# A change to a kernel

A Trainium2 kernel in raw Bass. Each change is traced through the code before it is run; then its result is given, and at the end why.

## The inputs

From the reference program:

~~~python
D_MODEL = 1024
BATCH = 1
SEQ = 512
DEPTH = 1
DEC_BATCH = 1
DEC_SEQ = 1024
PAST_LEN = 128
GRID_W = 64
N_ATTN_HEADS = 8
HEAD_DIM = 64
ATTN_WIDTH = N_ATTN_HEADS * HEAD_DIM
WIN_ROWS_MAX = 8
WIN_COLS = 16
CONV_WIDTH = D_MODEL - ATTN_WIDTH
CONV_GROUPS = 8
CONV_K = 31
IN_COLS = 3 * ATTN_WIDTH + 2 * CONV_WIDTH
N_EXPERTS = 16
EC_FACTOR = 2
D_EXPERT = 2816
N_MOD = 6
EPS = 1e-6
kernel_name = "hymba_na_conformer_ec_encoder"
_drawn_inputs = setup_inputs
def setup_inputs(seed: int = 0) -> dict:
    key = jax.random.key(seed)
    ks = jax.random.split(key, 24)
    f32 = jnp.float32
    nrm = lambda k, shape, s: (jax.random.normal(k, shape, f32) * s).astype(f32)
    return {
        "x_prompt": nrm(ks[0], (BATCH, SEQ, D_MODEL), 1.0),
        "x_sample": nrm(ks[1], (DEC_BATCH, DEC_SEQ, D_MODEL), 1.0),
        "c_prompt": nrm(ks[2], (BATCH, D_MODEL), 1.0),
        "c_sample": nrm(ks[3], (DEC_BATCH, D_MODEL), 1.0),
        "ada_w": nrm(ks[4], (D_MODEL, N_MOD * D_MODEL), 0.5 * D_MODEL ** -0.5),
        "ada_b": nrm(ks[5], (N_MOD * D_MODEL,), 0.01),
        "norm1_g": 1.0 + nrm(ks[6], (D_MODEL,), 0.01),
        "w_in": nrm(ks[7], (D_MODEL, IN_COLS), D_MODEL ** -0.5),
        "q_norm_g": 1.0 + nrm(ks[8], (HEAD_DIM,), 0.01),
        "k_norm_g": 1.0 + nrm(ks[9], (HEAD_DIM,), 0.01),
        "rpb": nrm(ks[10], (N_ATTN_HEADS, 2 * WIN_ROWS_MAX - 1, 2 * WIN_COLS - 1), 0.1),
        "conv_w": nrm(ks[11], (CONV_K, CONV_WIDTH), CONV_K ** -0.5),
        "conv_b": nrm(ks[12], (CONV_WIDTH,), 0.01),
        "conv_ln_g": 1.0 + nrm(ks[13], (CONV_WIDTH,), 0.01),
        "conv_ln_b": nrm(ks[14], (CONV_WIDTH,), 0.01),
        "w_out": nrm(ks[15], (D_MODEL, D_MODEL), D_MODEL ** -0.5),
        "norm2_g": 1.0 + nrm(ks[16], (D_MODEL,), 0.01),
        "w_router": nrm(ks[17], (D_MODEL, N_EXPERTS), D_MODEL ** -0.5),
        "w_gate": nrm(ks[18], (N_EXPERTS, D_MODEL, D_EXPERT), D_MODEL ** -0.5),
        "w_up": nrm(ks[19], (N_EXPERTS, D_MODEL, D_EXPERT), D_MODEL ** -0.5),
        "w_down": nrm(ks[20], (N_EXPERTS, D_EXPERT, D_MODEL), D_EXPERT ** -0.5),
    }
def setup_inputs(seed=0):
    import zlib
    import numpy as np
    out = dict(_drawn_inputs(seed))
    spreads = {}
    factors = {'ada_b': 6.957,
     'norm1_g': 8.0,
     'q_norm_g': 8.0,
     'k_norm_g': 8.0,
     'rpb': 8.0,
     'conv_b': 8.0,
     'conv_ln_g': 8.0,
     'conv_ln_b': 29.766,
     'norm2_g': 8.0}
    for name, (base, spread) in spreads.items():
        noise = np.random.default_rng([zlib.crc32(name.encode()), seed]).standard_normal(out[name].shape)
        drawn = base * np.exp(spread * noise) if base else spread * noise
        out[name] = jnp.asarray(drawn.astype(out[name].dtype))
    for name, factor in factors.items():
        out[name] = (out[name] * factor).astype(out[name].dtype)
    return out
~~~

## The kernel

This version passes the check below. Parts that the changes do not touch are left out, as marked.

~~~python
import itertools
from contextlib import ExitStack
import numpy as np
import concourse.bass as bass
from concourse import mybir
F32 = mybir.dt.float32
F32R = mybir.dt.float32r
U32 = mybir.dt.uint32
ALU = mybir.AluOpType
ACT = mybir.ActivationFunctionType
AX = mybir.AxisListType
P = 128
D = 1024
KD = D // P
PROMPT, SAMPLE = 512, 1024
TOKENS = PROMPT + SAMPLE
TILES = TOKENS // P
NCH = TOKENS // 512
MODS = 6
# ... lines 20 to 23 left out
GRID_W, WIN_ROWS, WIN_COLS = 64, 8, 16
CONV_K = 31
PAD = CONV_K // 2
EXPERTS, FACTOR, FF = 16, 2, 2816
EPS = 1e-6
CAP_P = FACTOR * PROMPT // EXPERTS
CAP_S = FACTOR * SAMPLE // EXPERTS
CAP = CAP_P + CAP_S
FT = FF // P
CHUNKS = FT // 2
NEG = -1e30
Q_COLS, K_COLS = 16, 32
COL_BLOCKS = GRID_W // Q_COLS
KEY_COL0 = [min(max(Q_COLS * j - WIN_COLS // 2, 0), GRID_W - K_COLS) for j in range(COL_BLOCKS)]
ROW_SETS = [(0, 0, 0, 8, 8, 0), (PROMPT, 0, 0, 12, 16, 256), (PROMPT, 8, 4, 12, 16, 640)]
# ... lines 39 to 51 left out
MIX_ORDER = list(range(PROMPT // P, TILES)) + list(range(PROMPT // P))
CHUNK_ORDER = [MIX_ORDER[4 * n] // 4 for n in range(TILES // 4)]
ROUNDS = CAP_S // 8
EARLY_ROUNDS = (CAP_S - CAP_P) // 8
# ... lines 56 to 140 left out
AHEAD_MODS = 2
PAIRS_K = KD // 2
# ... lines 143 to 167 left out
def front(nc, A, sem, sb, ps, ada_d, rows_of, x_d, qk_d, conv_d, v_d, vw_d,
# ... lines 169 to 178 left out
    index = {job: i for i, (s, job) in enumerate(flat)}
# ... lines 180 to 200 left out
    def gated_by(j):
        return sum(dves[:Z_TILES.index(("value", j)) + 1])
# ... lines 203 to 213 left out
    with ExitStack() as c:
# ... lines 215 to 221 left out
        w_hi = sb(c, "w_hi", [P, 2, KD, P], F32R)
# ... lines 223 to 227 left out
        st = sb(c, "st1", [P, 4, TILES])
# ... lines 229 to 235 left out
        def view(at, *dims):
# ... lines 237 to 239 left out
            flat_view = shared[:, at:at + size]
# ... lines 241 to 250 left out
        at = 6 * TOKENS
        u1, acc1, sg, u0, acc0 = (view(at, UW), view(at + UW, AW), view(at + UW + AW, TOKENS),
                                  view(at + UW + AW + TOKENS, UW), view(at + 2 * UW + AW + TOKENS, AW))
        u, acc = (u0, u1), (acc0, acc1)
        U_P, U_S = 0, PROMPT + 2 * PAD
        A_P, A_S = 0, PROMPT + 2 * PAD
# ... lines 257 to 261 left out
        HALF_K = KD // 2
# ... lines 263 to 268 left out
        def x_turned_at(half):
            return psZ[:, 2 + 3 * half, :].rearrange("p (k q) -> p k q", q=P)
        def kept_at(half, t):
            return xhT[:, HALF_K * half:HALF_K * (half + 1), t * P:(t + 1) * P]
# ... lines 273 to 286 left out
        def split_hi(act, ct):
# ... lines 288 to 290 left out
            act.activation(w_hi[:, ct % 2], w_raw[:, ct % WR], ACT.Copy).then_inc(w_hi_ready, 1)
        def split_lo(dve, ct):
            dve.wait_ge(w_hi_ready, ct + 1)
            dve.tensor_tensor(w_lo[:, ct % 2], w_raw[:, ct % WR], w_hi[:, ct % 2].bitcast(F32),
                              ALU.subtract).then_inc(w_lo_ready, 1)
        def chunk(n):
            return slice(n * 512, (n + 1) * 512)
        def parts(store):
            return 2 if store[1] == "conv" else 2 * COL_BLOCKS if store[1] == "v" and Z_TILES[store[2]][1] < 2 else 1
        def conv_cols(n):
            at = A_P if n == 0 else A_S + (n - 1) * 512
            return slice(at, at + 512)
        def by_block(ap):
            return ap.rearrange("p (r j c) -> p j r c", j=COL_BLOCKS, c=Q_COLS)
        with nc.Block() as block:
# ... lines 306 to 309 left out
            def _(sp):
# ... lines 311 to 317 left out
                def load_aw(i):
                    sp.wait_ge(ada_half, i - PAIRS_K + 1 if i < PAIRS_K + HALF_SLOTS else i - HALF_SLOTS + 1)
                    m, half = divmod(i, 2)
                    sp.dma_start(aw[half_slot(i)], aw_v[:, 4 * half:4 * half + 4, m * D:(m + 1) * D]).then_inc(
# ... lines 322 to 357 left out
                for s in range(NZ + 3):
# ... lines 359 to 361 left out
                    if s == LAST:
                        sp.wait_ge(w_lo_ready, NZ)
                        for w, kind in enumerate("qk"):
                            wait_store(sp, "qk", Z_TILES.index((kind, 0)))
                            sp.dma_start(qk0[:, w, :], qk_d[4 * w]).then_inc(qk_first, 16)
                    if s == LAST + 1:
                        for j in range(2):
                            wait_store(sp, "v", Z_TILES.index(("v", j)))
# ... lines 370 to 412 left out
            def _(pe):
# ... lines 414 to 417 left out
                def turn_x(t):
                    pe.wait_ge(xn_ready, t + 1)
                    for half, kept in enumerate((xT_act, xT_dve)):
                        if t >= 1:
                            pe.wait_ge(kept, t)
                        for k in range(HALF_K):
                            at = (HALF_K * half + k) * P
                            mm = pe.transpose(x_turned_at(half)[:, k, :], xt[:, t, at:at + P], ident[:, :])
# ... lines 426 to 438 left out
                def ada(i):
                    m, half = divmod(i, 2)
                    wait_half(pe, i)
                    if half == 0:
# ... lines 443 to 448 left out
                    for k in range(4):
                        for g in range(CG):
                            mm = pe.matmul(psS[32 * g:32 * g + 32, m % 2, 0:GC], cs[:, 4 * half + k, :],
                                           aw[half_slot(i)][:, k, g * GC:(g + 1) * GC], start=(half == 0 and k == 0),
                                           stop=(half == 1 and k == 3))
# ... lines 454 to 459 left out
                def z_part(s, n, k):
                    bank = psZ[:, 3 * (s % 2) + n, :]
                    pe.matmul(bank, w_hi[:, s % 2, k, :], h_hi[:, k, chunk(n)], start=(k == 0), stop=False)
                    pe.matmul(bank, w_hi[:, s % 2, k, :], h_lo[:, k, chunk(n)], start=False, stop=False)
                    return pe.matmul(bank, w_lo[:, s % 2, k, :], h_hi[:, k, chunk(n)], start=False, stop=(k == KD - 1))
                def side(job):
                    i = index[job]
# ... lines 467 to 497 left out
                def both(k, n):
                    pe.wait_ge(h_lo_ready, H_ORDER.index((k, n)) + 1)
# ... lines 500 to 582 left out
            def _(act):
# ... lines 584 to 593 left out
                def square_x(t):
                    wait_tile(act, t)
                    act.activation(squares, xt[:, t, :], ACT.Square,
                                   accum_out=st[:, 0, t:t + 1]).then_inc(sq_done, 1)
                    act.wait_ge(sq_done, t + 1)
                    act.activation(st[:, 1, t:t + 1], st[:, 0, t:t + 1], ACT.Ln, bias=eps_col[:, :],
                                   scale=1.0 / D).then_inc(lnx_done, 1)
                    act.wait_ge(lnx_done, t + 1)
                    act.activation(st[:, 3, t:t + 1], st[:, 1, t:t + 1], ACT.Exp, scale=-0.5).then_inc(r_done, 1)
# ... lines 603 to 676 left out
                for s in range(NZ + 3):
# ... lines 678 to 687 left out
                    for job in jobs[s]:
                        kind, j, n = job
                        i = index[job]
# ... lines 691 to 708 left out
                    for job in jobs[s]:
                        kind, j, n = job
                        if kind in ("var", "ss"):
                            act.wait_ge(side_act, sum(s_act[:index[job] + 1]))
# ... lines 713 to 729 left out
            def _(pool):
# ... lines 731 to 734 left out
                for at in (U_P, U_P + PAD + PROMPT, U_S, U_S + PAD + SAMPLE):
                    m = pool.memset(u0[:, at:at + PAD], 0.0)
                m.then_inc(pads_set, 1)
                pool.wait_ge(ada_half, HALVES)
                for at in (U_P, U_P + PAD + PROMPT, U_S, U_S + PAD + SAMPLE):
                    m = pool.memset(u1[:, at:at + PAD], 0.0)
# ... lines 741 to 750 left out
            def _(dve):
# ... lines 752 to 758 left out
                def pair_mods(q):
                    dve.wait_ge(ada_turned, q + 1)
                    turned, ks = pair_turned_at(q), slice(2 * q, 2 * q + 2)
# ... lines 762 to 784 left out
                def mod_squares(m):
# ... lines 786 to 790 left out
                    for grp in range(2):
                        if m == 3:
                            last = dve.tensor_copy(modq[:, grp, 0, :], mod_sq[:, :, grp])
                        else:
                            last = dve.scalar_tensor_tensor(out=modq[:, grp, 1, :], in0=mod_sq[:, :, grp], scalar=1.0,
                                                            in1=vecs[:, 2 * KD:3 * KD], op0=ALU.add, op1=ALU.mult)
                    last.then_inc(modq_steps, 1)
                pair_bias = ada_b2[:, 0:AHEAD_MODS, :].rearrange("p m n -> p (m n)")
                def normalise(t):
                    dve.wait_ge(r_done, t + 1)
                    dve.tensor_scalar(xt[:, t, :], xt[:, t, :], st[:, 3, t:t + 1], None, ALU.mult).then_inc(xn_ready, 1)
# ... lines 802 to 804 left out
                def low_part(k, n):
                    i, grp, cols = H_ORDER.index((k, n)) + 1, min(n, 1), chunk(n)
# ... lines 807 to 909 left out
def store_v_window(sp, vw_d, tile, j, row, at, stored):
    first = row * GRID_W + KEY_COL0[j]
    sp.dma_start(vw_d[j].rearrange("(t r c) d -> c r t d", r=2, c=K_COLS)[:, row, :, at * P:(at + 1) * P],
# ... lines 913 to 916 left out
def load_v(sp, v, v_d, j, n0, n1, half, loaded):
    v_rows = v_d.rearrange("(n r c) d -> r c n d", r=4, c=GRID_W)
    cols = slice(half * (WA // 2), (half + 1) * (WA // 2))
# ... lines 920 to 922 left out
def attend(nc, A, sem, sb, ps, store_counts, qk_d, v_d, vw_d, ada_d, conv_d, ident, attn, bias_p, bias_s, qk0, v, conv, wo, mh, ml, gate1, wr, w_raw):
# ... lines 924 to 938 left out
    FIRST = slice(MIX_ORDER[0] * P, (MIX_ORDER[0] + 1) * P)
    with ExitStack() as c:
# ... lines 941 to 959 left out
        def bias_of(h, s, j):
            at, w = ROW_SETS[s][5], ROW_SETS[s][3] * K_COLS
            if h >= 2:
                return bias[:, (h - 2) % 4, PATTERN[j], at:at + w]
            if s == 0:
                return bias_p[:, h, PATTERN[j], :]
            at -= ROW_SETS[1][5]
            return bias_s[:, h, PATTERN[j], at:at + w]
        with nc.Block() as block:
            @block.sync
            def _(sp):
# ... lines 971 to 983 left out
                heads(1, slice(0, TOKENS), qk_loaded[1])
# ... lines 985 to 989 left out
                for t in (2, 3):
                    heads(t, slice(0, TOKENS), qk_loaded[t])
# ... lines 992 to 1001 left out
            def _(pe):
                def scores(i):
                    h, b, s, j = unit(i)
                    t0, qr, kr, rows, _, _ = ROW_SETS[s]
# ... lines 1006 to 1010 left out
                    at = t0 + qr * GRID_W + j * P
                    q = qk[h // 2 % 2][lo:lo + DH, 0, at:at + P]
                    k = qk[h // 2 % 2][lo:lo + DH, 1, t0 + kr * GRID_W:t0 + (kr + rows) * GRID_W].rearrange(
                        "p (r c) -> p r c", c=GRID_W)[:, :, KEY_COL0[j]:KEY_COL0[j] + K_COLS]
                    pe.matmul(psS[:, i % 4, 0:rows * K_COLS], q, k, start=True, stop=True).then_inc(s_done, 1)
# ... lines 1016 to 1025 left out
                def pv(u):
                    h, b, s, j = unit(2 * u)
                    t0, qr, kr, rows, _, _ = ROW_SETS[s]
                    first = V_ROWS.index((t0, kr))
# ... lines 1030 to 1038 left out
                    for m in range(rows // 4):
                        for w in range(2):
                            mm = pe.matmul(psO[w * DH:(w + 1) * DH, u % 2, 0:P],
                                           v[:, (first + m) * COL_BLOCKS + j, (h + w) * DH:(h + w + 1) * DH], pT[:, u % 2, m, w, :],
                                           start=(m == 0), stop=(m == rows // 4 - 1))
# ... lines 1044 to 1103 left out
            def _(act):
# ... lines 1105 to 1111 left out
                def w_hi(k):
                    act.wait_ge(w_loaded[k], 32)
                    act.activation(wo[:, k, 0, :], w_raw[:, k, :], ACT.Copy).then_inc(w_hi_ready, 1)
                for u in range(PAIRS + 2):
# ... lines 1116 to 1121 left out
                    if u >= PAIRS:
                        act.wait_ge(o_done, PAIRS - COL_BLOCKS)
                        w_hi(u - PAIRS)
# ... lines 1125 to 1138 left out
                w_hi(2)
def square_cols(row):
    return row.rearrange("p (q b i) -> p b q i", q=P // 32, i=32)
def top_op(dve, vals, idxu, affT, n, top_v, top_i, top_d):
    r, op = divmod(n, TOP_OPS)
    sl8 = slice(8 * r, 8 * r + 8)
# ... lines 1145 to 1154 left out
def mix(nc, A, sem, sb, ps, rows_of, x_d, y_d, conv_d, xhat_d, ident, eps_col, modv, a2, affT, attn,
# ... lines 1156 to 1172 left out
    with ExitStack() as c:
        w_hi, w_lo = wo[:, :, 0, :], wo[:, :, 1, :]
# ... lines 1175 to 1180 left out
        HALVES = (slice(0, D // 2), slice(D // 2, D))
        HALF_TURNS = KD // 2
        st = small[:, 0:4 * TILES].rearrange("p (a t) -> p a t", t=TILES)
# ... lines 1184 to 1189 left out
        with nc.Block() as block:
# ... lines 1191 to 1220 left out
            def _(pe):
# ... lines 1222 to 1224 left out
                def mix_part(s, n, ks):
                    for k in ks:
                        if s == 0 and n == 0:
                            pe.wait_ge(w_lo_ready, k + 1)
                        for i, (m, w) in enumerate(((mh, w_hi), (mh, w_lo), (ml, w_hi))):
# ... lines 1230 to 1297 left out
            def _(act):
                def split(t):
# ... lines 1300 to 1303 left out
                    at = MIX_ORDER[t] * P
                    act.activation(mh[:, t % 2, 0:4], attn[:, :, at:at + P], ACT.Copy)
                    act.activation(mh[:, t % 2, 4:8], conv[:, t // 4, :, t % 4 * P:(t % 4 + 1) * P], ACT.Copy).then_inc(m_hi, 1)
                act.preload_act_table_set("natural_log_exp_and_others")
                for k in range(3, KD):
                    act.wait_ge(w_loaded[k], 32)
                    act.activation(w_hi[:, k, :], w_raw[:, k, :], ACT.Copy).then_inc(w_hi_ready, 1)
# ... lines 1311 to 1313 left out
                for s in range(TILES + 2):
                    if s >= 2:
                        parts_out(s - 2)
                    if s == TILES:
                        act.wait_ge(x1_ready, TILES + 1)
                        act.activation(tg[:, HALVES[1]], xt[:, LAST % XR, HALVES[1]], ACT.Square,
                                       accum_out=st[:, 0, LAST:LAST + 1]).then_inc(sq_done, 1)
                        act.wait_ge(sq_done, TILES + 1)
                        act.wait_ge(ln_done, TILES)
                        act.activation(st[:, 1, LAST:LAST + 1], st[:, 0, LAST:LAST + 1], ACT.Ln, bias=st[:, 2, 1:2],
                                       scale=1.0 / D).then_inc(ln_done, 1)
                        act.wait_ge(ln_done, TILES + 1)
                        act.activation(st[:, 3, LAST:LAST + 1], st[:, 1, LAST:LAST + 1], ACT.Exp, scale=-0.5).then_inc(r_done, 1)
# ... lines 1327 to 1329 left out
                        act.activation(xh[:, LAST % 2, HALVES[1]], xt[:, LAST % XR, HALVES[1]], ACT.Copy,
                                       scale=st[:, 3, LAST:LAST + 1]).then_inc(xh_last, 1)
                    elif 1 <= s < TILES:
                        t = s - 1
                        act.wait_ge(x1_ready, t + 1)
                        act.activation(tg, xt[:, t % XR, :], ACT.Square,
                                       accum_out=st[:, 0, t:t + 1]).then_inc(sq_done, 1)
                        act.wait_ge(sq_done, t + 1)
                        act.activation(st[:, 1, t:t + 1], st[:, 0, t:t + 1], ACT.Ln, bias=eps_col[:, :],
                                       scale=1.0 / D).then_inc(ln_done, 1)
                        act.wait_ge(ln_done, t + 1)
                        act.activation(st[:, 3, t:t + 1], st[:, 1, t:t + 1], ACT.Exp, scale=-0.5).then_inc(r_done, 1)
# ... lines 1342 to 1360 left out
                    if s == LAST:
                        act.wait_ge(x1_ready, TILES)
                        act.activation(tg[:, HALVES[0]], xt[:, LAST % XR, HALVES[0]], ACT.Square,
                                       accum_out=st[:, 2, 0:1]).then_inc(sq_done, 1)
                        act.wait_ge(sq_done, TILES)
                        act.activation(st[:, 2, 1:2], st[:, 2, 0:1], ACT.Identity, bias=eps_col[:, :], scale=1.0 / D).then_inc(ln_done, 1)
            @block.vector
            def _(dve):
                def split(t):
                    at = MIX_ORDER[t] * P
                    dve.wait_ge(m_hi, t + 2)
                    dve.tensor_tensor(ml[:, t % 2, 0:4], attn[:, :, at:at + P], mh[:, t % 2, 0:4].bitcast(F32),
# ... lines 1373 to 1375 left out
                for k in range(2, KD):
                    dve.wait_ge(w_hi_ready, k + 1)
                    dve.tensor_tensor(w_lo[:, k, :], w_raw[:, k, :], w_hi[:, k, :].bitcast(F32),
# ... lines 1379 to 1384 left out
                def logits_back(t):
# ... lines 1386 to 1388 left out
                    at = 32 * routed_set(MIX_ORDER[t])
                    if t >= 2:
                        dve.wait_ge(aff_t, t - 1)
                    dve.tensor_scalar(af[:, t % 2, at:at + EXPERTS], ex[:, t % 2, :], lg[:, 3, t % 2:t % 2 + 1], None,
                                      ALU.mult).then_inc(aff_ready, 1)
                def keep_affinities(t):
                    at, cols = 32 * routed_set(MIX_ORDER[t]), slice((t % 4) * P, (t % 4 + 1) * P)
                    dve.wait_ge(aff_t, t + 1)
                    out = affT[at:at + EXPERTS, cols] if at or t == LAST else affP[:, cols]
                    dve.tensor_copy(out, psL[at:at + EXPERTS, 1, 0:P]).then_inc(aff_out, 1)
# ... lines 1399 to 1413 left out
                for s in range(1, TILES + 2):
# ... lines 1415 to 1433 left out
                    if s < TILES + 1:
                        t = s - 1
                        cols = slice(0, D) if t < LAST else HALVES[0]
                        dve.wait_ge(r_done, t + 1)
                        if t >= 2:
                            dve.wait_ge(xhT_done, t - 1)
                            dve.wait_ge(xh_stored[t % 2], 16 * (t // 2))
                        dve.tensor_scalar(xh[:, t % 2, cols], xt[:, t % XR, cols], st[:, 3, t:t + 1], None, ALU.mult).then_inc(xh_ready, 1)
                    if s >= 2:
                        logits_back(s - 2)
                    if s == LAST:
                        dve.wait_ge(x_loaded[LAST % XR], 16 * (LAST // XR + 1))
                        dve.wait_ge(sq_done, LAST)
                        last_half(0)
                    top_ops(s, 1)
                    if s + 1 < TILES:
                        split(s + 1)
                    if s == TILES:
                        t = s - 1
                        dve.wait_ge(xhT_done, TILES + 1)
                        dve.wait_ge(logit_done, 2 * t - 3)
                        for k in range(HALF_TURNS, KD):
                            m = dve.tensor_scalar(h2[:, t % 2, k, :], psT[:, k // 4, (k % 4) * P:(k % 4 + 1) * P],
                                                  a2[:, group(MIX_ORDER[t]), k:k + 1], modv[:, group(MIX_ORDER[t]), 2, k:k + 1],
                                                  ALU.mult, ALU.add)
                        m.then_inc(h2_ready, 1)
                    if s >= 2:
                        keep_affinities(s - 2)
                    top_ops(s, 2)
def experts(nc, A, sem, sb, ps, y_d, ada_d, xhat_d, ident, vecs, modq, affT, vals, idxu):
    RING_GU, RING_DN = 3, 3
    HS, DS = 4, 3
    AHEAD, BEHIND = 2, 2
    PARTS = 4
    def part_of(part):
        return range(part * KD // PARTS, (part + 1) * KD // PARTS)
    top_v, top_i, top_d = sem("top_vals"), sem("top_idx"), sem("top_drop")
    idx_f, tT_done, sel_ready = sem("idx_float"), sem("top_turned"), sem("sel_ready")
    flipped, merged = sem("second_half_flipped"), sem("halves_merged")
    gate_loaded = sem("gate2_loaded")
    gu_loaded = [sem(f"w_gu_loaded{i}") for i in range(RING_GU)]
    dn_loaded = [sem(f"w_dn_loaded{i}") for i in range(RING_DN)]
    gu_hi, gu_lo = sem("w_gu_hi"), sem("w_gu_lo")
    dn_hi, dn_lo = sem("w_dn_hi"), sem("w_dn_lo")
    gu_done, dn_done = sem("gate_up_done"), sem("down_done")
    gu_low, gu_sum = sem("gate_up_low"), sem("gate_up_summed")
    silu_done, hid_done, hid_hi, hid_lo = sem("silu_done"), sem("hid_done"), sem("hid_hi"), sem("hid_lo")
    pool_steps = sem("pool_steps")
    idx_now, g_loaded_p, g_loaded_s = sem("idx_now"), sem("gathered_p"), sem("gathered_s")
    xp_rest = sem("xg_p_rest_zeroed")
    x_turned, xs_ready, x_hi, x_lo = sem("x_turned"), sem("xe_staged"), sem("xe_hi"), sem("xe_lo")
    s_sorted = sem("first_s_sorted")
    y_half, y_sent_s, y_sent_p, y_scaled = sem("y_half"), sem("scattered_s"), sem("scattered_p"), sem("y_scaled")
    def last_user(j, ring, count):
        return j - ring if j >= ring else max(range(j % ring, count, ring)) - count
# ... lines 1489 to 1494 stand in the diff
        return i - 5 if 5 <= i < 5 + GROUPS else None
    def staged_in(i):
        return i - 11 if 11 <= i < 11 + KD else None
    with ExitStack() as c:
        raw_gu = sb(c, "raw_gu", [P, RING_GU, 2, 2, KD * P])
        raw_dn = sb(c, "raw_dn", [P, RING_DN, 2, D])
        w_hi = sb(c, "w_gu_hi_part", [P, 2, 2, KD * P], F32R)
        w_lo = sb(c, "w_gu_lo_part", [P, 2, 2, KD * P], F32R)
        d_hi = sb(c, "w_dn_hi_part", [P, DS, D], F32R)
        d_lo = sb(c, "w_dn_lo_part", [P, DS, D], F32R)
        xg = sb(c, "xg", [P, 2 * D])
        xg_s, xg_p = xg[:, 0:D], xg[:, D:2 * D]
        x32 = xg[:, 0:GROUPS * W32].rearrange("p (j d) -> p j d", d=W32)
        xst = sb(c, "xst", [P, KD, CAP])
        spread_to = xst[:, :, :].rearrange("p k t -> p (k t)")[:, 0:SQ * P].rearrange("p (j t) -> p j t", t=P)
        xe = sb(c, "xe", [P, KD, 2, CAP], F32R)
        low = sb(c, "low", [P, 2, 2, CAP])
        gu = sb(c, "gu", [P, 2, 2, CAP])
        sl = sb(c, "sl", [P, 2, CAP])
        hid = sb(c, "hid", [P, 2, CAP])
        hs = sb(c, "hs", [P, HS, 2 * CAP], F32R)
        ye = sb(c, "ye", [P, D])
        yp = sb(c, "yp", [P, D])
        gate2 = sb(c, "gate2", [P, 2, D])
        idxf = sb(c, "idxf", [80, CAP_S])
        flip = sb(c, "flip", [P, P])
        top = sb(c, "top", [P, 2, 80])
        keep = sb(c, "keep", [P, 3, EXPERTS])
        gsel = sb(c, "gsel", [P, 48])
        isel = sb(c, "isel", [P, 48], U32)
        iall = sb(c, "iall", [P, EXPERTS], U32)
        pidx = sb(c, "pidx", [CAP_P, EXPERTS])
        irow = sb(c, "irow", [P, EXPERTS * GROUPS], U32)
        gnow = sb(c, "gnow", [P, 2])
        inow = sb(c, "inow", [P, GROUPS + 2], U32)
        psG = ps(c, "psG", [P, 4, 512])
        psY = ps(c, "psY", [P, 4, 512])
        def e_at(ap, e):
            return ap[bass.ds(e, 1)]
        w_gu = A["w_gu"]
        w_dn = A["w_down"].rearrange("e (c t p) d -> e c p t d", c=CHUNKS, t=2)
        with nc.Block() as block:
            @block.sync
            def _(sp):
                sp.dma_start(flip[:, :], A["flip"]).then_inc(gate_loaded, 16)
                def load_gu(e, ci, first):
                    back = last_user(ci, RING_GU, CHUNKS)
                    if first and ci == RING_GU - 1:
                        sp.wait_ge(g_loaded_p, 16)
                        sp.wait_ge(g_loaded_s, 16)
                    if not (first and back < 0):
# ... lines 1546 to 1548 left out
                def load_dn(e, ci, first):
                    back = last_user(ci, RING_DN, CHUNKS)
                    if not (first and back < 0):
                        sp.wait_ge(dn_lo, (e * CHUNKS + back + 1) * 2)
# ... lines 1553 to 1560 left out
                            for grp in range(2):
                                sp.dma_start(gate2[:, grp, :], ada_d[grp:grp + 1, 5 * D:6 * D].to_broadcast([P, D])).then_inc(
                                    gate_loaded, 16)
                    load_dn(e, CHUNKS - 1, first)
                loads(0, True)
                with sp.Fori(1, EXPERTS) as e:
                    loads(e, False)
            @block.tensor
            def _(pe):
                def fill(count):
                    for _ in range(count):
                        pe.matmul(psY[:, 1, 0:P], ident[:, :], ident[:, :], start=True, stop=True)
                pe.wait_ge(top_v, ROUNDS - 2)
                fill(11)
                pe.wait_ge(top_v, ROUNDS)
                own = slice(CAP_S - CAP_P, CAP_S)
                pe.transpose(psG[:, 0, 0:80], vals[:, :], ident[0:80, 0:80])
                pe.transpose(psG[0:CAP_P, 3, 0:EXPERTS], vals[0:EXPERTS, own], ident[0:EXPERTS, 0:EXPERTS]).then_inc(tT_done, 1)
                fill(4)
                pe.wait_ge(idx_f, 1)
                pe.transpose(psG[:, 1, 0:80], idxf[:, :], ident[0:80, 0:80])
                pe.transpose(psG[0:CAP_P, 3, EXPERTS:2 * EXPERTS], idxf[0:EXPERTS, own],
                             ident[0:EXPERTS, 0:EXPERTS]).then_inc(tT_done, 1)
                pe.wait_ge(gate_loaded, 16)
                fill(1)
                pe.wait_ge(merged, 1)
                pe.matmul(psG[:, 2, 0:2 * EXPERTS], flip[:, :], top[:, :, 64:80], start=True, stop=True).then_inc(flipped, 1)
                fill(5)
                pe.wait_ge(merged, 6)
                pe.wait_ge(xp_rest, 4)
                for j in range(GROUPS):
                    rank = 32 * j % P
                    n, ranks = (P, keep[:, 2, :]) if 32 * j < P else (CAP_P, pidx[:, :])
                    mm = pe.matmul(psY[:, 0, j * EXPERTS:(j + 1) * EXPERTS],
                                   spread_to[0:n, rank // 32, :], ranks, start=True, stop=True)
                mm.then_inc(flipped, 1)
                fill(5)
                pe.wait_ge(sel_ready, 2)
                pe.wait_ge(xp_rest, 3)
                pe.wait_ge(merged, 7)
                fill(2)
                pe.wait_ge(merged, 8)
                for k in range(KD):
                    mm = pe.transpose(psG[:, k // 4, (k % 4) * P:(k % 4 + 1) * P], yp[:, k * P:(k + 1) * P], ident[:, :])
                mm.then_inc(x_turned, HALF)
                for k in range(KD):
                    if k % HALF == 0:
                        pe.wait_ge(s_sorted, k // HALF + 1)
                    mm = pe.transpose(psG[:, 2 + k // 4, (k % 4) * P:(k % 4 + 1) * P], ye[:, k * P:(k + 1) * P], ident[:, :])
                    if k % HALF == HALF - 1:
                        mm.then_inc(x_turned, HALF)
# ... lines 1612 to 1618 stand in the diff
                        pe.wait_ge(x_lo, e + PARTS)
                    if not (first and i < 2):
                        pe.wait_ge(gu_sum, n - 1)
                    parts = PARTS if first and i == 0 else 1
                    for part, m in itertools.product(range(parts), range(2)):
                        if parts == PARTS and m == 0:
                            pe.wait_ge(x_lo, part + 1)
                        pe.wait_ge(gu_lo, 2 * n + m + 1)
                        bank = psG[:, 2 * a + m]
                        for k in range(part * KD // parts, (part + 1) * KD // parts):
                            wh, wl = (w[:, a, m, k * P:(k + 1) * P] for w in (w_hi, w_lo))
                            pe.matmul(bank[:, 0:2 * CAP], wh, xe[:, k, :, :].rearrange("p a b -> p (a b)"), start=(k == 0), stop=False,
# ... lines 1631 to 1641 stand in the diff
                        else:
                            pe.wait_ge(y_scaled, 4 * e)
                    st, en = i == 0, i == FT - 1
                    s_hi, pp, s_lo = (hs[:, i % HS, at * P:(at + 1) * P] for at in range(3))
                    for h in range(2):
                        wh, wl = (w[:, i % DS, h * 512:(h + 1) * 512] for w in (d_hi, d_lo))
# ... lines 1648 to 1665 stand in the diff
            def _(pool):
                def gather_first():
                    pool.wait_ge(sel_ready, 1)
                    pool.indirect_dma_start(out=xg_p[0:CAP_P, :], out_offset=None, in_=xhat_d,
                                            in_offset=bass.IndirectOffsetOnAxis(ap=isel[0:CAP_P, 0:1], axis=0)).then_inc(g_loaded_p, 16)
                    pool.wait_ge(sel_ready, 2)
                    pool.indirect_dma_start(out=xg_s[:, :], out_offset=None, in_=xhat_d,
                                            in_offset=bass.IndirectOffsetOnAxis(ap=iall[:, 0:1], axis=0)).then_inc(g_loaded_s, 16)
                x_parts = xhat_d.rearrange("t (q d) -> (t q) d", q=SQ)
                def gather_groups():
                    for j in range(GROUPS):
                        pool.indirect_dma_start(out=x32[:, j, :], out_offset=None, in_=x_parts,
                                                in_offset=bass.IndirectOffsetOnAxis(ap=inow[:, j:j + 1], axis=0)).then_inc(g_loaded_s, 16)
                def scatter(e):
                    pool.wait_ge(y_scaled, 4 * e + 2)
                    pool.sem_inc(pool_steps)
                    pool.indirect_dma_start(out=y_d[1], out_offset=bass.IndirectOffsetOnAxis(ap=inow[:, GROUPS + 1:GROUPS + 2], axis=0),
                                            in_=ye[:, :], in_offset=None, compute_op=ALU.add).then_inc(y_sent_s, 16)
                    pool.wait_ge(y_scaled, 4 * e + 4)
                    pool.sem_inc(pool_steps)
                    pool.indirect_dma_start(out=y_d[0], out_offset=bass.IndirectOffsetOnAxis(ap=inow[0:CAP_P, GROUPS:GROUPS + 1], axis=0),
                                            in_=yp[0:CAP_P, :], in_offset=None, compute_op=ALU.add).then_inc(y_sent_p, 16)
                    pool.wait_ge(y_sent_s, 16 * (e + 1))
                    pool.wait_ge(y_sent_p, 16 * (e + 1))
                pool.memset(gsel[:, :], 0.0).then_inc(xp_rest, 1)
                pool.wait_ge(xp_rest, 1)
                pool.memset(isel[:, :], 0).then_inc(xp_rest, 1)
                pool.wait_ge(xp_rest, 2)
                pool.memset(yp[CAP_P:P, :], 0.0).then_inc(xp_rest, 1)
                pool.wait_ge(xp_rest, 3)
                pool.tensor_copy(spread_to[:, :, :].rearrange("p j (q t) -> p j q t", t=32),
                                 ident[:, :].rearrange("p (j t) -> p j t", t=32).unsqueeze(2).to_broadcast([P, SQ, SQ, 32])).then_inc(xp_rest, 1)
                pool.wait_ge(xp_rest, 4)
                gather_first()
                pool.wait_ge(merged, 7)
                def expert(e, last):
                    pool.wait_ge(x_turned, GROUPS * e + FIRST_TURNS)
                    pool.tensor_copy(inow[:, GROUPS:GROUPS + 1], isel[:, bass.ds(e, 1)])
                    m = pool.tensor_copy(inow[:, GROUPS + 1:GROUPS + 2], isel[:, bass.ds(e + 32, 1)])
                    if not last:
                        m = pool.tensor_copy(inow[:, 0:GROUPS], irow[:, bass.ds(GROUPS * e + GROUPS, GROUPS)])
                    m.then_inc(idx_now, 1)
                    pool.wait_ge(idx_now, e + 1)
                    pool.sem_inc(pool_steps)
                    if not last:
                        gather_groups()
                    scatter(e)
                with pool.Fori(0, EXPERTS - 1) as e:
                    expert(e, False)
                expert(EXPERTS - 1, True)
            def splits(e, i, last):
                if i + AHEAD < FT:
                    return e, i + AHEAD
                return None if last else (e + 1, i + AHEAD - FT)
            @block.scalar
            def _(act):
                def stage(e, k):
                    if k == 0:
                        act.wait_ge(x_turned, GROUPS * e + FIRST_TURNS)
                    for grp, cols in ((1, slice(0, P)), (0, slice(P, CAP))):
# ... lines 1726 to 1728 left out
                def hi(e, i, m):
# ... lines 1730 to 1734 left out
                    act.activation(w_hi[:, i % 2, m], raw_gu[:, s, m, i % 2], ACT.Copy).then_inc(gu_hi, 1)
                def hi_down(e, i, first):
# ... lines 1737 to 1741 left out
                    back = last_user(i, DS, FT)
                    if not (first and back < 0):
                        act.wait_ge(dn_done, e * FT + back + 1)
                    act.activation(d_hi[:, i % DS], raw_dn[:, s, i % 2], ACT.Copy).then_inc(dn_hi, 1)
                def xsplit(e):
                    act.wait_ge(xs_ready, KD * (e + 1))
                    act.activation(xe[:, :, 0, :], xst[:, :, :], ACT.Copy).then_inc(x_hi, 1)
                def yhalf(e):
                    act.wait_ge(pool_steps, 3 * e + 1)
                    act.wait_ge(dn_done, (e + 1) * FT)
                    act.activation(yp[0:CAP_P, :], psY[CAP_P:P, 2:4, :].rearrange("p a b -> p (a b)"), ACT.Copy).then_inc(y_half, 1)
                def step(e, i, first, last):
                    a = i % 2
                    n = e * FT + i
                    nxt = splits(e, i, last)
                    act.wait_ge(gu_done, n + 1)
                    act.activation(low[:, a], psG[:, 2 * a:2 * a + 2, CAP:2 * CAP], ACT.Copy).then_inc(gu_low, 1)
                    if nxt and i < FT - 1:
                        hi(*nxt, 0)
                    if nxt and i == FT - 1:
                        xsplit(e + 1)
                    act.wait_ge(gu_sum, n + 1)
                    act.activation(sl[:, a, :], gu[:, a, 0, :], ACT.Silu).then_inc(silu_done, 1)
                    if nxt and i < FT - 1:
                        hi(*nxt, 1)
                    if i == FT - 1:
                        hi_down(e, i, first)
                    back = last_user(i, HS, FT)
                    if not (first and back < 0):
                        act.wait_ge(dn_done, e * FT + back + 1)
                    act.wait_ge(hid_done, n + 1)
                    act.activation(hs[:, i % HS, 0:CAP], hid[:, a, :], ACT.Copy).then_inc(hid_hi, 1)
                    if i < FT - 1:
                        hi_down(e, i, first)
                    if staged_in(i) is not None and not last:
                        stage(e + 1, staged_in(i))
                    if nxt and i == FT - 1:
                        hi(*nxt, 0)
                        hi(*nxt, 1)
                def expert(e, first, last):
                    for i in range(FT):
                        if i == 0 and not first:
                            yhalf(e - 1)
                        step(e, i, first, last)
# ... lines 1786 to 1789 left out
                for ks in (slice(0, HALF), slice(HALF, KD)):
# ... lines 1791 to 1793 left out
                for part in range(PARTS // 2):
                    for k in part_of(part):
                        m = act.activation(xst[:, k, 0:P], psG[:, 2 + k // 4, (k % 4) * P:(k % 4 + 1) * P], ACT.Identity,
# ... lines 1797 to 1800 left out
                    ks = slice(part_of(part)[0], part_of(part)[-1] + 1)
                    act.activation(xe[:, ks, 0, :], xst[:, ks, :], ACT.Copy).then_inc(x_hi, 1)
                for part in range(PARTS // 2, PARTS):
                    act.wait_ge(merged, 9 + part)
                    ks = slice(part_of(part)[0], part_of(part)[-1] + 1)
                    act.activation(xe[:, ks, 0, :], xst[:, ks, :], ACT.Copy).then_inc(x_hi, 1)
                for e in range(EXPERTS):
                    expert(e, e == 0, e == EXPERTS - 1)
                yhalf(EXPERTS - 1)
            @block.vector
            def _(dve):
# ... lines 1812 to 1815 left out
                dve.tensor_copy(top[:, :, :], psG[:, 0:2, 0:80]).then_inc(merged, 1)
                dve.wait_ge(merged, 1)
                dve.wait_ge(xp_rest, 3)
                dve.tensor_copy(gsel[0:CAP_P, 0:EXPERTS], psG[0:CAP_P, 3, 0:EXPERTS])
                dve.tensor_copy(isel[0:CAP_P, 0:EXPERTS], psG[0:CAP_P, 3, EXPERTS:2 * EXPERTS]).then_inc(sel_ready, 1)
                dve.tensor_copy(pidx[:, :], psG[0:CAP_P, 3, EXPERTS:2 * EXPERTS])
                first, second = top[:, :, 32:48], psG[:, 2, 0:2 * EXPERTS].rearrange("p (a e) -> p a e", a=2)
# ... lines 1823 to 1836 left out
                def rows_to_gather():
                    dve.wait_ge(flipped, 2)
                    dve.tensor_scalar(irow[:, :].rearrange("p (e j) -> p j e", j=GROUPS),
                                      psY[:, 0, 0:GROUPS * EXPERTS].rearrange("p (j e) -> p j e", j=GROUPS),
                                      float(SQ), vecs[:, 3 * KD:3 * KD + 1], ALU.mult, ALU.add).then_inc(merged, 1)
                def lo(e, i, m):
                    dve.wait_ge(gu_hi, 2 * (e * FT + i) + m + 1)
                    dve.tensor_tensor(w_lo[:, i % 2, m], raw_gu[:, (i // 2) % RING_GU, m, i % 2],
                                      w_hi[:, i % 2, m].bitcast(F32), ALU.subtract).then_inc(gu_lo, 1)
                def lo_down(e, i):
                    dve.wait_ge(dn_hi, e * FT + i + 1)
                    dve.tensor_tensor(d_lo[:, i % DS], raw_dn[:, (i // 2) % RING_DN, i % 2],
                                      d_hi[:, i % DS].bitcast(F32), ALU.subtract).then_inc(dn_lo, 1)
                def xsplit(e):
                    dve.wait_ge(x_hi, e + PARTS)
                    dve.tensor_tensor(xe[:, :, 1, :], xst[:, :, :], xe[:, :, 0, :].bitcast(F32), ALU.subtract).then_inc(x_lo, 1)
                def y_out(e):
                    dve.wait_ge(pool_steps, 3 * e + 1)
                    dve.tensor_copy(gnow[:, 0:1], gsel[:, bass.ds(e, 1)])
                    dve.tensor_copy(gnow[:, 1:2], gsel[:, bass.ds(e + 32, 1)]).then_inc(y_scaled, 1)
                    dve.wait_ge(y_scaled, 4 * e + 1)
                    dve.wait_ge(dn_done, (e + 1) * FT)
                    dve.scalar_tensor_tensor(out=ye[:, :], in0=psY[:, 0:2, :].rearrange("p a b -> p (a b)"), scalar=gnow[:, 1:2],
                                             in1=gate2[:, 1, :], op0=ALU.mult, op1=ALU.mult).then_inc(y_scaled, 1)
                    dve.wait_ge(y_half, e + 1)
                    dve.tensor_tensor(yp[0:CAP_P, :], psY[0:CAP_P, 2:4, :].rearrange("p a b -> p (a b)"), yp[0:CAP_P, :],
                                      ALU.add).then_inc(y_scaled, 1)
                    dve.wait_ge(y_scaled, 4 * e + 3)
                    dve.scalar_tensor_tensor(out=yp[0:CAP_P, :], in0=yp[0:CAP_P, :], scalar=gnow[0:CAP_P, 0:1],
                                             in1=gate2[0:CAP_P, 0, :], op0=ALU.mult, op1=ALU.mult).then_inc(y_scaled, 1)
                def step(e, i, first, last):
                    a = i % 2
                    n = e * FT + i
                    nxt = splits(e, i, last)
                    dve.wait_ge(gu_low, n + 1)
                    if not (first and i < 2):
                        dve.wait_ge(hid_lo, n - 1)
                    dve.tensor_tensor(gu[:, a], psG[:, 2 * a:2 * a + 2, 0:CAP], low[:, a], ALU.add).then_inc(gu_sum, 1)
                    if nxt and i < FT - 1:
                        lo(*nxt, 0)
                    if nxt and i == FT - 1:
                        xsplit(e + 1)
                    dve.wait_ge(gu_sum, n + 1)
                    dve.wait_ge(silu_done, n + 1)
                    dve.tensor_tensor(hid[:, a, :], sl[:, a, :], gu[:, a, 1, :], ALU.mult).then_inc(hid_done, 1)
                    if nxt and i < FT - 1:
                        lo(*nxt, 1)
                    dve.wait_ge(hid_hi, n + 1)
                    part = hs[:, i % HS]
                    dve.tensor_tensor(part[:, CAP:CAP + CAP_P], hid[:, a, P:CAP], part[:, P:CAP].bitcast(F32), ALU.subtract)
                    dve.tensor_tensor(part[:, CAP + CAP_P:2 * CAP], hid[:, a, 0:P], part[:, 0:P].bitcast(F32),
                                      ALU.subtract).then_inc(hid_lo, 1)
                    lo_down(e, i)
                    j = squared_in(i)
                    if j is not None and not last:
# ... lines 1892 to 1894 left out
                    if nxt and i == FT - 1:
                        lo(*nxt, 0)
                        lo(*nxt, 1)
                def expert(e, first, last):
                    for i in range(FT):
                        if i == 0 and not first:
                            if e == 1:
                                dve.wait_ge(gate_loaded, 48)
                            y_out(e - 1)
                        step(e, i, first, last)
# ... lines 1905 to 1909 left out
                dve.tensor_copy(yp[0:CAP_P, :].rearrange("p (b q i) -> p b q i", q=SQ, i=32),
                                square_cols(xg_p[0:CAP_P, :])).then_inc(merged, 1)
                dve.wait_ge(x_turned, 4)
                def sample_part(part):
                    for k in part_of(part):
                        m = dve.tensor_scalar(xst[:, k, 0:P], psG[:, 2 + k // 4, (k % 4) * P:(k % 4 + 1) * P],
                                              modq[:, 1, 1, k:k + 1], modq[:, 1, 0, k:k + 1], ALU.mult, ALU.add)
                    m.then_inc(merged, 1)
                def lo_part(part):
                    ks = slice(part_of(part)[0], part_of(part)[-1] + 1)
                    dve.wait_ge(x_hi, part + 1)
                    dve.tensor_tensor(xe[:, ks, 1, :], xst[:, ks, :], xe[:, ks, 0, :].bitcast(F32), ALU.subtract).then_inc(x_lo, 1)
                for k in range(KD):
                    m = dve.tensor_scalar(xst[:, k, P:CAP], psG[:, k // 4, (k % 4) * P:(k % 4) * P + CAP_P],
# ... lines 1924 to 1936 left out
                for e in range(EXPERTS):
                    expert(e, e == 0, e == EXPERTS - 1)
                y_out(EXPERTS - 1)
_OUTS = [((1, PROMPT, D), "float32"), ((1, SAMPLE, D), "float32")]
def bias_layout(rpb):
# ... lines 1942 to 1944 left out
    for t0, qr0, kr0, rows, grid_rows, at in ROW_SETS:
        for j in (0, 1, 3):
            for q in range(P):
# ... lines 1948 to 1950 left out
                for kr in range(rs, rs + WIN_ROWS):
                    a = (kr - r + WIN_ROWS - 1) * (2 * WIN_COLS - 1) + (cs - cq + WIN_COLS - 1)
                    b = at + (kr - kr0) * K_COLS + cs - KEY_COL0[j]
                    where[q, PATTERN[j], b:b + WIN_COLS] = np.arange(a, a + WIN_COLS)
    return np.ascontiguousarray(padded[:, where])
def lay_out(inputs):
# ... lines 1957 to 1971 left out
    ahead = b.reshape(MODS, PAIRS_K, 2, P)[0:AHEAD_MODS].transpose(0, 2, 1, 3).reshape(4, AHEAD_MODS * 2 * P)
    later = b.reshape(MODS, 4, D // 4)[AHEAD_MODS:].transpose(1, 0, 2).reshape(4, -1)
    a["ada_bias"] = np.ascontiguousarray(np.concatenate([ahead, later], axis=1))
# ... lines 1975 to 2002 left out
~~~

## The check

Each version is built for the chip and then run in the instruction-level simulator with its race detector on. The run must end, and the outputs must be finite and agree with the reference within bounds. A version can fail by a data race, a semaphore race, a deadlock, NaN or inf, wrong values, a read of memory that it has not written, or a refusal by the build. The simulator fills memory that was never written with NaN and refuses most reads of bytes that still belong to an earlier tile.

## Change 1, to the kernel above

~~~diff
--- before.py
+++ after.py
@@ -1489,6 +1489,7 @@
     SQ = P // 32
     GROUPS = CAP // 32
     W32 = D // SQ
+    SMALL_AT = (4, 6)
     HALF = KD // 2
     FIRST_TURNS = KD + HALF
     def squared_in(i):
@@ -1612,7 +1613,7 @@
                 fill(4)
                 pe.wait_ge(merged, 10)
                 fill(3)
-                def gate_up(e, i, first, last):
+                def gate_up(e, i, first, last, ahead=None):
                     a = i % 2
                     n = e * FT + i
                     if i == 0 and not first:
@@ -1631,11 +1632,20 @@
                                       skip_group_check=True)
                             mm = pe.matmul(bank[:, 0:CAP], wl, xe[:, k, 0, :], start=False, stop=(k == KD - 1),
                                            skip_group_check=True)
+                            if ahead is not None and m == 1 and k in SMALL_AT:
+                                if k == SMALL_AT[0]:
+                                    pe.wait_ge(dn_lo, e * FT + ahead + 1)
+                                    pe.wait_ge(hid_lo, e * FT + ahead + 1)
+                                small_down(ahead, SMALL_AT.index(k), False)
                     mm.then_inc(gu_done, 1)
-                def down(e, i, first):
+                def small_down(i, h, last):
+                    return pe.matmul(psY[0:CAP_P, 2 + h, :], hs[:, i % HS, P:CAP], d_lo[:, i % DS, h * 512:(h + 1) * 512],
+                                     start=False, stop=last, skip_group_check=True)
+                def down(e, i, first, ahead):
                     n = e * FT + i
-                    pe.wait_ge(dn_lo, n + 1)
-                    pe.wait_ge(hid_lo, n + 1)
+                    if not ahead:
+                        pe.wait_ge(dn_lo, n + 1)
+                        pe.wait_ge(hid_lo, n + 1)
                     if i == 0:
                         if first:
                             pe.wait_ge(merged, 7)
@@ -1648,18 +1658,33 @@
                         pe.matmul(psY[:, h, :], s_hi, wh, start=st, stop=False)
                         pe.matmul(psY[:, h, :], s_hi, wl, start=False, stop=False)
                         pe.matmul(psY[:, h, :], s_lo, wh, start=False, stop=en)
-                        pe.matmul(psY[:, 2 + h, :], pp, wh, start=st, stop=False)
-                        mm = pe.matmul(psY[:, 2 + h, :], pp, wl, start=False, stop=en)
+                        mm = pe.matmul(psY[:, 2 + h, :], pp, wh, start=st, stop=en, skip_group_check=True)
+                        if not ahead:
+                            mm = small_down(i, h, en)
                     mm.then_inc(dn_done, 1)
                 def expert(e, first, last):
                     for i in range(FT - 2):
-                        gate_up(e, i, first, last)
+                        ahead = i - BEHIND if i > BEHIND else None
+                        gate_up(e, i, first, last, ahead)
                         if i >= BEHIND:
-                            down(e, i - BEHIND, first)
+                            down(e, i - BEHIND, first, ahead is not None)
                     gate_up(e, FT - 2, first, last)
                     gate_up(e, FT - 1, first, last)
                     for i in range(FT - 2 - BEHIND, FT):
-                        down(e, i, first)
+                        down(e, i, first, False)
+                for e in range(EXPERTS):
+                    expert(e, e == 0, e == EXPERTS - 1)
+                pe.wait_ge(gu_sum, EXPERTS * FT)
+                w = w_hi[:, 0, 0, :]
+                for columns, rows in ((192, P), (256, P), (384, P), (192, 64), (512, 64)):
+                    for i in range(8):
+                        pe.matmul(psG[0:rows, i % 2, 0:columns], w[:, i * P:i * P + rows],
+                                  xe[:, i % 2:i % 2 + 2, :, :].rearrange("p k a b -> p (k a b)")[:, 0:columns], start=True, stop=True)
+                pe.wait_ge(y_scaled, 4 * EXPERTS)
+                for half, columns in ((0, 384), (1, 192), (0, 192), (1, 384)) * 3 + ((0, 512), (1, 512)) * 3:
+                    at = slice(64 * half, 64 * half + 64)
+                    pe.matmul(psG[:, half, 0:columns], w[at, 0:P],
+                              xe[at, 0:2, :, :].rearrange("p k a b -> p (k a b)")[:, 0:columns], start=True, stop=True)
                 for e in range(EXPERTS):
                     expert(e, e == 0, e == EXPERTS - 1)
             @block.gpsimd
~~~

### Trace

1. The hunks in order.
   - Hunk 1 adds the constant `SMALL_AT = (4, 6)`.
   - Hunk 2 gives `gate_up` an `ahead` argument.
   - Hunk 3 lets `gate_up` issue two `small_down` matmuls at m=1, k=4 and 6, after waits on `dn_lo` and `hid_lo`. It defines `small_down` (psY banks 2 and 3, partitions 0:64) and makes the waits of `down` conditional.
   - Hunk 4 removes the full `pp`·`wl` matmul from `down`, sets skip_group_check on `pp`·`wh`, and passes `ahead` in `expert`. It also inserts an expert loop, 40 matmuls into psG banks 0 and 1, a wait on `y_scaled`, and 18 half-row matmuls. The old expert loop stays behind them as context, so tensor runs all experts twice.

2. Is the arithmetic kept? CAP_P=64, CAP_S=128, CAP=192. In `hs`, columns 0:128 are the sample high part, 128:192 the prompt high part, 192:256 the prompt low part (`part[:, CAP:CAP + CAP_P]`), and 256:384 the sample low part. `pp` is columns 128:256, so output rows 0:64 hold prompt high and rows 64:128 prompt low. The old `pp`·`wl` gave high·low in rows 0:64 and low·low in rows 64:128. `small_down` uses `hs[:, i % HS, P:CAP]`, the prompt high part, into `psY[0:CAP_P, 2 + h, :]`. Only the low·low product is lost, a second-order term. `yhalf` and `y_out` still sum rows 0:64 and 64:128.

3. Which steps get which form? FT=22 and the loop covers i=0..19.
   - i=0, 1: no `down`.
   - i=2: `i > BEHIND` is false, so `ahead` is None and `down(0)` issues its own small matmuls.
   - i=3: `ahead`=1, then `down(1, ..., True)`.
   - i=19: `ahead`=17, then `down(17)`.
   - Tail: `range(18, 22)` with False.
   Each of 0..21 gets exactly one pair (h=0, 1). `SMALL_AT.index(4)`=0 and `index(6)`=1, the right halves.

4. Could a small matmul meet cleared or stale written-bits? At i=0, `pp`·`wh` has start=True on all 128 partitions of the bank; the small matmul follows with start=False. The Trainium skill's PSUM page says a first_mm write clears the bits and sets those of its columns, and that a matmul without it adds where they are set. Small matmul 1 comes in `gate_up(3)`, after `down(0)` in program order, so it adds. Partitions 0:64 are two whole quadrants, all set by then. In the next expert, small matmul 1 again follows that expert's `down(0)`, which waited on `y_scaled` 4e. At i=21, `pp`·`wh` carries stop=True and the small matmul follows it; the same page says last_mm has no observable effect, and both have skip_group_check=True. The values stand.

5. Is the psG group harmed by the interleaving? The small matmuls write psY only. `mm` is not reassigned by them, and the k=7, m=1 matmul still carries `gu_done`. `ahead` is None for i=0, so the four-part form is not involved.

6. Can the earlier waits deadlock? Take `gate_up(e, 10)`, ahead=8. It needs `hid_lo` and `dn_lo` at e*22+9.
   - Vector step 8 issues `lo(10,0)`, `hid_done`, `lo(10,1)`, `hid_lo`, `lo_down(8)`.
   - Scalar step 8 waits on `dn_done` for 4 (`last_user(8, 4)`) and, in `hi_down(8)`, for 5.
   - Tensor issued `down(4)` after `gate_up(6)` and `down(5)` after `gate_up(7)`, both before `gate_up(10)`.
   - `gu_done` for 8 is also earlier.
   At i=3, ahead=1: `last_user(1, 4)`=21-22=-1 and `last_user(1, 3)`=19-22=-3, so the previous expert's entries 21 and 19, already issued. At i=19, ahead=17: entries 13 and 14, issued at i=15 and 16. No cycle. Some lines of `hi` and `hi_down` are left out; the ring waits shown do not point at `gate_up(i)`.

7. Are hs and d_lo protected for the new reads? `down(8)` has no wait of its own, but the same tensor queue waited in `gate_up(10)` for the same values. Slots 8%4 and 8%3 are rewritten only after `dn_done` counts entry 8, and that increment sits on the last matmul of `down(8)`, later than both small reads. The TensorE page says matmuls start and complete in program order. Closed by `act.wait_ge(dn_done, e * FT + back + 1)`.

8. The inserted psG matmuls: do they disturb psG readers? `pe.wait_ge(gu_sum, EXPERTS * FT)` is 352, the last vector read of psG; each such read waited on `gu_low`, so the scalar reads are finished too. No later expert is staged. Operands: `w` is [P, 1024] of F32R; `i * P` reaches 896, plus 128 gives 1024. `xe[:, i % 2:i % 2 + 2]` flattens to 768 columns, of which at most 512 are used: one bank. `w_hi`, `xe` are written long before and no longer rewritten.

9. The half-row matmuls: `w[at, 0:P]` starts at partition 0 or 64, a valid row position, K=64 for both operands. Row tile 0 writes bank 0 and row tile 64 writes bank 1, so two different row tiles never share a bank here, as the PSUM page requires. The neighbouring full-height matmuls use rows of both. A group-check complaint against the preceding skipped groups? The last matmul of each earlier gate bank had stop=True, and each new one has start=True and stop=True.

10. The second run of the experts: does it race or hang? Before it, `pe.wait_ge(y_scaled, 4 * EXPERTS)` requires 64, which is the last increment of `y_out(15)`. That DVE chain has waited on `y_half` 16 and `dn_done` 352, so all psY reads by both engines are finished. Waits in the second run: `gu_sum` up to 350, below the 352 already waited for; `gu_lo` up to 704 equals 2*352; `x_lo` up to 15+4=19, reached by 4+15; `dn_lo`, `hid_lo` up to 352; `y_scaled` up to 60; `merged` 7. All are met. None hangs.

11. Could second-run increments satisfy someone's wait wrongly? `gu_done` and `dn_done` climb from 352 to 704. Their printed waiters, scalar `step`, `hi_down`, `yhalf` and vector `y_out`, ended before `y_scaled` 64: scalar's last wait precedes `y_half` 16, on which vector waited. The last scatter reads `ye` and `yp` in SBUF, which tensor cannot write. The repeated results stay in PSUM, finite and unread.

12. Weighing. No fault was followed to an end. The riskiest new accesses are the repeated psY and psG writes, closed by `pe.wait_ge(y_scaled, 4 * EXPERTS)`, and the early small matmuls, closed by the moved waits and by `down(0)` opening the banks first. What remains is the simulator's view of mixed group checks and a longer run. The forecast is that the version passes, only slower.

Verdict before the run: it passes the check (chance of passing: 84 in 100).

### Result

The version passed the check.

## Why change 1 passed

A near version failed with a data race:

~~~text
PsumBankConflict: PSUM bank conflict (core 0): PE WRITE(psY) and the earlier DVE READ(psY) both use PSUM bank 4, partitions 0-31, and nothing orders them: the earlier instruction is DVE instruction #3521 and engine PE is only synchronized with DVE instructions through #3518.
[cut]
~~~

From that version to this one:

~~~diff
--- before.py
+++ after.py
@@ -1681,7 +1681,8 @@
                         pe.matmul(psG[0:rows, i % 2, 0:columns], w[:, i * P:i * P + rows],
                                   xe[:, i % 2:i % 2 + 2, :, :].rearrange("p k a b -> p (k a b)")[:, 0:columns], start=True, stop=True)
+                pe.wait_ge(y_scaled, 4 * EXPERTS)
                 for half, columns in ((0, 384), (1, 192), (0, 192), (1, 384)) * 3 + ((0, 512), (1, 512)) * 3:
                     at = slice(64 * half, 64 * half + 64)
-                    pe.matmul(psG[:, 2 + half, 0:columns], w[at, 0:P],
+                    pe.matmul(psG[:, half, 0:columns], w[at, 0:P],
                               xe[at, 0:2, :, :].rearrange("p k a b -> p (k a b)")[:, 0:columns], start=True, stop=True)
                 for e in range(EXPERTS):
~~~

The easiest place to break is the repeated expert loop. In its first trip `first` is true again, so `down(0)` takes `if first: pe.wait_ge(merged, 7)`, which was met long before, and not the `y_scaled` wait. It then writes psY with start=True while `y_out(EXPERTS - 1)` may still be reading psY.

The added `pe.wait_ge(y_scaled, 4 * EXPERTS)` stops that. 64 is the last increment of `y_out(15)`, which follows its `y_half` 16 and `dn_done` 352 waits, so every Vector and Scalar read of psY is done.

The near version lacked this wait. Its message names a PE write of psY and an earlier DVE read in bank 4, partitions 0-31, with PE synchronized only through #3518 and the read at #3521. Bank 4 is likely `psY[:, 0]`, and the pair is likely the repeat's first `psY[:, h, :]` matmul against the `ye` product in `y_out(15)`. The move of the half-row matmuls from `2 + half` to `half` concerns psG, which the message does not name. That two engines on one bank and quadrant must be ordered comes from the PSUM page of the Trainium skill and from the message.

The early small matmuls hold because `down(0)` opens banks `2 + h` first, and because `gate_up` has already waited for `dn_lo` and `hid_lo`.

On a chip. No chip run of this version is shown, and a pass in the simulator leaves that open.

The trace in hindsight. The forecast was right. Step 10 decided it: it tied 64 on `y_scaled` to the end of `y_out(15)` and listed `merged` 7 as the repeat's own wait, though it did not say that this stale wait would leave psY open without the new line. Recounted: 40 and 18 extra matmuls, 352 and 704 counts, `x_lo` 19, ring entries 21 and 19, then 13 and 14; all agree. The pass settles step 9's and step 12's doubt about group checks with skipped and unskipped matmuls mixed, for this simulator only. Step 6 left part of the deadlock question to omitted lines of `hi` and `hi_down`; the run ended, so no cycle lay there. That the version is slower is not run.

To carry over. When a loop is issued a second time on one engine, check each wait that its `first` flag skips or replaces with an already met count, and find a wait that orders the repeat behind the other engines' last PSUM reads.
